# A change to a kernel

A Trainium2 kernel in raw Bass. Each change is traced through the code before it is run; then its result is given, and at the end why.

## The inputs

From the reference program:

~~~python
D_MODEL = 1024
BATCH = 1
SEQ = 256
DEPTH = 2
HEAD_DIM = 64
N_HEADS = 4
BRANCH_WIDTH = N_HEADS * HEAD_DIM
N_BRANCHES = 4
Q_BLOCK = 128
RMS_EPS = 1e-6
DSW_PATTERNS = ((128, 1), (512, 4), (2048, 16))
MLA_Q_RANK = 192
MLA_KV_RANK = 128
MLA_NOPE_DIM = 64
MLA_ROPE_DIM = 32
MLA_V_DIM = 64
ROPE_THETA = 10000.0
NSA_CMP_BLOCK = 32
NSA_CMP_STRIDE = 16
NSA_CMP_HIDDEN = 128
NSA_SEL_BLOCK = 64
NSA_TOP_N = 16
NSA_WINDOW = 512
NSA_KV_DIM = 64
NSA_FORCE_SCORE = 1e9
N_ALIBI_HEADS = 8
D_IN = sum(w for _, w in IN_SPLITS)
N_MIXERS = 2
N_ATTN_LAYERS = (DEPTH + 1) // 2
N_RWKV_LAYERS = DEPTH // 2
DA_HEADS = 8
DA_HEAD_DIM = D_MODEL // (2 * DA_HEADS)
DA_QBLOCK = 128
RMS_EPS_2 = 1e-5
RW_HEAD = 64
RW_HEADS = D_MODEL // RW_HEAD
RW_DECAY_LORA = max(32, int(round(1.8 * D_MODEL ** 0.5 / 32)) * 32)
RW_AAA_LORA = max(32, int(round(1.8 * D_MODEL ** 0.5 / 32)) * 32)
RW_MV_LORA = max(32, int(round(1.3 * D_MODEL ** 0.5 / 32)) * 32)
RW_GN_EPS = 64e-5
MOE_GROUPS = 4
def setup_inputs(seed=0):
    out = dict(first_inputs(seed))
    for name, value in second_inputs(seed + 1).items():
        if name != "x":
            out[name + "_2"] = value
    return out
def setup_inputs(seed=0):
    import zlib
    import numpy as np
    out = dict(_drawn_inputs(seed))
    spreads = {}
    factors = {'mla_q_norm': 7.563,
     'mla_kv_norm': 4.418,
     'nsa_b1': 8.0,
     'nsa_b2': 6.786,
     'b_merge': 8.0,
     'attn_subln_g_2': 6.259,
     'rw_w1_2': 8.0,
     'rw_w2_2': 8.0,
     'rw_a0_2': 5.66,
     'rw_k_k_2': 8.0,
     'rw_k_a_2': 7.034,
     'rw_lnx_g_2': 22.492,
     'rw_lnx_b_2': 24.318,
     'moe_rg_b_2': 8.0,
     'moe_re_b_2': 8.0}
    for name, (base, spread) in spreads.items():
        noise = np.random.default_rng([zlib.crc32(name.encode()), seed]).standard_normal(out[name].shape)
        drawn = base * np.exp(spread * noise) if base else spread * noise
        out[name] = __import__('jax').numpy.asarray(drawn.astype(out[name].dtype))
    for name, factor in factors.items():
        out[name] = (out[name] * factor).astype(out[name].dtype)
    return out
~~~

## The kernel

This version passes the check below. Parts that the changes do not touch are left out, as marked.

~~~python
import math
from contextlib import ExitStack
import numpy as np
import concourse.bass as bass
from concourse import mybir
F = mybir.dt.float32
ALU = mybir.AluOpType
ACT = mybir.ActivationFunctionType
AX = mybir.AxisListType.X
ADD, SUB, MUL, MAX, MIN = ALU.add, ALU.subtract, ALU.mult, ALU.max, ALU.min
P = 128
S = 256
D = 1024
NT = 2
KT = 8
L1 = 2
RING = 4
MORE = 4
# ... lines 19 to 36 left out
        for tt in range(NT):
# ... lines 38 to 40 left out
    per_tile("bc", np.stack([np.where(dist >= 0, -sl_c[h] * dist, NEG) for h in HORD]))
# ... lines 42 to 47 left out
    for tt in range(NT):
# ... lines 49 to 117 left out
        self.tiles, self.of = tiles, {}
        self.restart()
    def restart(self):
        self.next, self.free, self.held = 0, [()] * len(self.tiles), set()
# ... lines 122 to 127 left out
        old, self.free[i] = self.free[i], free
        self.of[name] = i
        return self.tiles[i], old
    def last(self, name):
        self.of[name] = len(self.tiles) - 1
# ... lines 133 to 135 left out
class Chunks:
    def __init__(self, sems):
        self.sems, self.at = sems, {}
    def landed(self, name):
        k, _, count = self.at.get(name, (0, None, 16))
        return self.sems[k], count
# ... lines 142 to 145 left out
def bc(ap, shape):
    return ap.to_broadcast(shape)
# ... lines 148 to 157 left out
def wcols(ap, kt, w):
    return ap[:, 0:kt * w].rearrange("p (k n) -> p k n", k=kt)
def memory(nc, T, out, ctx):
    m = Memory()
    tabs = tables()
    def sb(name, w, parts=P):
# ... lines 164 to 167 left out
    m.dve, m.act, m.pool, m.pe = Done(sem("dve_done")), Done(sem("act_done")), Done(sem("pool_done")), Done(sem("pe_done"))
    m.engines = (m.dve, m.act, m.pool, m.pe)
    m.ps = Slots([ctx.enter_context(nc.psum_tensor(f"ps{i}", [P, 1024], F))[:, :] for i in range(4)])
# ... lines 171 to 176 left out
    m.hb = sb("hb", 2 * D).rearrange("p (t d) -> p t d", t=NT)
    m.hT = sb("hT", 2 * D).rearrange("p (k s) -> p k s", k=KT)
# ... lines 179 to 182 left out
    def carve(w):
        a = arena[:, at[0]:at[0] + w]
        at[0] += w
        assert at[0] <= 21900, at[0]
        return a
# ... lines 188 to 196 left out
    m.idn = tab["idn"]
# ... lines 198 to 202 left out
    def vcol(name, k=0, parts=slice(0, P)):
        return m.vec[parts, VO[name] + k:VO[name] + k + 1]
    def rrow(name, w, off=0):
        return m.row[:, RO[name] + off:RO[name] + off + w]
    def sml(name, w):
        if name not in m.small_at:
            if m.small_next + w > 256:
                m.small_next = 0
            m.small_at[name] = m.small_next
            m.small_next += w
        o = m.small_at[name]
        return m.small[:, o:o + w]
    m.vcol, m.rrow, m.sml, m.VO = vcol, rrow, sml, VO
# ... lines 216 to 226 left out
    f.qT, f.kT = (carve(512).rearrange("p (j s) -> p j s", j=2) for _ in range(2))
    f.v = carve(512).rearrange("p (t n) -> p t n", t=NT)
    f.tmp = carve(1024)
# ... lines 230 to 234 left out
    f.sgates = [a.rearrange("p a b -> p (a b)") for a in (m.mT, m.hb, m.lnr)] + [arena[:, b0:b0 + 2048]]
# ... lines 236 to 241 left out
    f.qk, f.rp = (carve(512).rearrange("p (u n) -> p u n", u=16) for _ in range(2))
# ... lines 243 to 252 left out
    d = m.diff = Memory()
    d.qT, d.kT = (carve(2048).rearrange("p (h s) -> p h s", h=8) for _ in range(2))
    d.v, d.o = (carve(2048).rearrange("p (t n) -> p t n", t=NT) for _ in range(2))
# ... lines 256 to 262 stand in the diff
    e.gates, e.sel, e.pos = (carve(64).rearrange("p (t n) -> p t n", t=NT) for _ in range(3))
    e.flag, e.flag2 = (carve(16).bitcast(mybir.dt.int32) for _ in range(2))
    e.pad = carve(1)
# ... lines 266 to 271 left out
    e.hid = [m.hb[:, a, :] for a in range(2)]
    e.x2 = m.hb[:, 0, 0:512].rearrange("p (k e n) -> p k e n", k=KT, e=2)
    e.gu2, e.yb2 = m.hb[:, 0, 512:1024], m.hb[:, 1, 0:512]
    e.hs2, e.sg2 = (m.hb[:, 1, 512 + 256 * i:768 + 256 * i].rearrange("p (k a n) -> p k a n", k=4, a=2) for i in range(2))
# ... lines 276 to 289 left out
    r.rT, r.kT, r.kk, r.aT, r.Lc = (big() for _ in range(5))
# ... lines 291 to 302 left out
    r.S = [None, r.st.rearrange("p k n -> p (k n)"), tab["cz1"][:, 0:512], tab["cz1"][:, 512:1024]]
    return m
def tensor_program(t, m):
    pe, act, dve, pool = m.pe, m.act, m.dve, m.pool
    tab, idn, hT, x = m.tab, m.idn, m.hT, m.x
    ps = m.ps
    ps.restart()
    def mm(lst, name=None):
        for n, (o, l, r, first, last) in enumerate(lst):
            i = t.matmul(o, l, r, start=first, stop=last, skip_group_check=True)
            if n == len(lst) - 1:
                i.then_inc(*pe.one(name))
# ... lines 315 to 319 left out
    def tr(lst, name=None):
        for n, (o, a, e) in enumerate(lst):
            i = t.transpose(o, a, e)
            if n == len(lst) - 1:
                i.then_inc(*pe.one(name))
    def tile(name, *free):
        p, old = ps.take(name, *free)
        for engine, done in old:
            t.wait_ge(*engine(done))
        return p
    def proj_T(w, rhs, nk, outs):
        return [(o, w[:, k, c], rhs[:, k, :], k == 0, k == nk - 1) for o, c in outs for k in range(nk)]
    def proj_tok(lhs, w, nk, o, c):
        return [(o[i], lhs[:, k, i * P:(i + 1) * P], w[:, k, c], k == 0, k == nk - 1) for i in range(NT) for k in range(nk)]
# ... lines 334 to 362 left out
    def first_layer(l):
        f, L = m.first, f"l{l} "
        qT, kT, v, gates = f.qT, f.kT, f.v, []
# ... lines 366 to 368 left out
        def tok_major(name, wn, w, kw, c0, *free):
            p = tile(L + name, *free)
            o = p.rearrange("p (t n) -> p t n", t=NT)
            t.wait_ge(*m.w.landed(L + wn))
            mm(proj_tok(hT, wcols(m.w(L + wn), KT, kw), KT, [o[:, i, 0:w] for i in range(NT)], slice(c0, c0 + w)), L + name)
        def heads_T(name, wn, kw, c0, n, *free):
            p = tile(L + name, *free)
            t.wait_ge(*m.w.landed(L + wn))
            mm(proj_T(wcols(m.w(L + wn), KT, kw), hT, KT,
                      [(p[:, i * 256:(i + 1) * 256], slice(c0 + i * P, c0 + (i + 1) * P)) for i in range(2 * n)]), L + name)
        def fill(n=2):
            for _ in range(n):
# ... lines 381 to 385 left out
                t.wait_ge(*m.w.landed(wn))
                mm(proj_T(w, hT, KT, [(p[:, n_ * 256:(n_ + 1) * 256], slice((2 * (g % 2) + n_) * P, (2 * (g % 2) + n_ + 1) * P))
                                      for n_ in range(2)]), name)
        def score_qk(q, k):
            def go(p, i):
                SL = P * (i + 1)
                return [(p[:, hh * 512 + j * SL:hh * 512 + (j + 1) * SL], q[64 * hh:64 * hh + 64, j, i * P:(i + 1) * P],
                         k(hh, j)[:, 0:SL], True, True) for j in range(2) for hh in range(2)]
# ... lines 394 to 399 left out
        def merge(b):
            wn = L + f"branch{b}"
            w = wcols(m.w(wn), 2, D)
            for half in range(2):
                name = L + f"merge{b}{half}"
                p = tile(name, (dve, name + " out"))
                t.wait_ge(*m.w.landed(wn))
# ... lines 407 to 414 left out
        lst = proj_tok(hT, wcols(m.w(L + "in1"), KT, 512), KT, [o[:, i, :] for i in range(NT)], slice(0, 512))
        t.wait_ge(*m.w.landed(L + "in1"))
# ... lines 417 to 436 left out
        t.wait_ge(*dve(L + "b cq normed"))
# ... lines 438 to 443 left out
        lst = []
# ... lines 445 to 455 left out
        lst = []
# ... lines 457 to 480 left out
        t.wait_ge(*m.w.landed(L + "in4"))
        lst = [(p[:, 0:256], wv[:, k, 0:128], hT[:, k, :], k == 0, k == 7) for k in range(KT)]
# ... lines 483 to 490 left out
        lst = []
# ... lines 492 to 504 left out
        t.wait_ge(*m.w.landed(L + "nsa1"))
# ... lines 506 to 518 left out
        lst = [(p[64 * hh:64 * hh + 64, 0:32], m.w2n[l][:, 0, :], f.hid[:, 0, :], True, True) for hh in range(2)]
# ... lines 520 to 544 left out
        for s in range(2):
            w = S - s * P
            p = tile(L + f"d z{s}", (dve, L + f"d z{s}"))
            t.wait_ge(*act(L + "d kT"))
# ... lines 549 to 557 left out
        sp, lst = f.sp, []
# ... lines 559 to 569 left out
        lst = []
        for i in range(NT):
            for u, h in enumerate(HORD):
# ... lines 573 to 583 left out
        for i in range(NT):
            p = tile(L + f"out{i}", (dve, L + f"x{i}"))
            ws = [wcols(m.w(L + f"wout{half}"), KT, 512) for half in range(2)]
            for half in range(2):
                t.wait_ge(*m.w.landed(L + f"wout{half}"))
            for part in range(2):
                t.wait_ge(*dve(L + f"merged{part}"))
                lst = [(p[:, 512 * half:512 * half + 512], m.mT[:, k, i * P:(i + 1) * P], ws[half][:, k, :], k == 0, k == KT - 1)
                       for half in range(2) for k in range(4 * part, 4 * part + 4)]
                mm(lst, L + f"out{i}" if part else None)
    def final_norm(i):
# ... lines 595 to 613 stand in the diff
            t.wait_ge(*dve(f"{n} ln{i}"))
            tr([(p[:, k * P:(k + 1) * P], x[:, i, k * P:(k + 1) * P], idn) for k in range(KT)], name)
            p = tile(f"moe{l} route{i}", (dve, f"moe{l} logits{i}"))
            t.wait_ge(*act(name + " out a"))
            t.wait_ge(*dve(name + " out b"))
            mm([(p[:, 0:36], hT[:, k, i * P:(i + 1) * P], m.rw36[:, l, k, :], k == 0, k == KT - 1) for k in range(KT)], f"moe{l} route{i}")
# ... lines 620 to 646 stand in the diff
                 d.kT[64 * cc:64 * cc + 64, 2 * g + hl, 0:SL], True, True) for hl in range(2) for cc in range(2)], n)
        def back(g, i):
            n = f"da{g}{i} "
            a = (d.Sb, d.S2)[g % 2][i][:, 0:2 * P * (i + 1)]
            p = tile(n + "tr", (act, n + "pt"))
            t.wait_ge(*dve(n + "a"))
            tr([(p[:, c * P:(c + 1) * P], a[:, c * P:(c + 1) * P], idn) for c in range(2 * (i + 1))], n + "tr")
            p = tile(n + "pv", (act, n + "o"))
            t.wait_ge(*act(n + "pt"))
            lst = []
            for hl in range(2):
                for s in range(i + 1):
# ... lines 659 to 689 stand in the diff
        p = ps.last(M + "count")
        for i in range(NT):
            t.wait_ge(*dve(M + f"sel{i}"))
# ... lines 693 to 697 left out
        psum = ps.tiles
# ... lines 699 to 702 left out
        def gates_T(buf, name):
            tr([(buf[:, (2 * q + i) * P:(2 * q + i + 1) * P], e.og[q][:, i * P:(i + 1) * P], idn)
# ... lines 705 to 711 left out
        for half in range(2):
# ... lines 713 to 715 left out
        for pr in range(E // 2):
# ... lines 717 to 723 left out
            with t.If(many != 0):
                most = t.value_load(e.flag2[0:1, pr:pr + 1], min_val=0, max_val=1)
                with t.If(most != 0):
                    t.wait_ge(*dve(N + "all in"))
                    t.wait_ge(*act(N + "all in"))
                    for w in wg:
                        t.wait_ge(*m.w.landed(w))
# ... lines 731 to 741 left out
                    for w in wd:
                        t.wait_ge(*m.w.landed(w))
# ... lines 744 to 759 left out
                with t.Else():
# ... lines 761 to 772 left out
                    for q in range(4):
                        t.wait_ge(*m.w.landed(wg[q]))
# ... lines 775 to 782 left out
                    for q in range(2):
                        t.wait_ge(*m.w.landed(wd[q]))
# ... lines 785 to 796 left out
            with t.Else():
# ... lines 798 to 807 left out
                for q in range(4):
                    t.wait_ge(*m.w.landed(wg[q]))
# ... lines 810 to 817 left out
                for q in range(2):
                    t.wait_ge(*m.w.landed(wd[q]))
# ... lines 820 to 832 left out
        ps.free = [((dve, M + "experts"), (act, M + "experts"))] * 4
# ... lines 834 to 836 left out
    def rwkv():
        r = m.rw
        B = blocks(m)
        for half, n in enumerate(("rw in0", "rw in1")):
# ... lines 841 to 843 left out
        def proj(name, ready, src):
            for half in range(2):
                n = f"rw {name}{half}"
                p = tile(n, (act, n))
                t.wait_ge(*m.w.landed(n))
# ... lines 849 to 855 left out
        t.wait_ge(*m.w.landed("rw lora1"))
# ... lines 857 to 860 left out
        for base, n_ in ((0, "lw"), (64, "aT")):
            for half in range(2):
# ... lines 863 to 865 left out
                t.wait_ge(*m.w.landed("rw lora2"))
# ... lines 867 to 876 left out
        lst = [(p[:, 0:256], lv[:, k, 128:256], r.xb[:, k, :], k == 0, k == 7) for k in range(KT)]
        lst += [(p[0:32, 256:512], lv[:, k, 256:288], r.xb[:, k, :], k == 0, k == 7) for k in range(KT)]
        mm(lst, "rw g")
        ln = r.xx[:, 0:2, :]
        for n0 in range(0, 4, 2):
            p = tile(f"rw kk{n0}", (dve, f"rw kk{n0} out"))
            t.wait_ge(*dve("rw ln"))
# ... lines 884 to 892 left out
        t.wait_ge(*dve("rw rk"))
        mm([(p[:, i * 512 + 2 * k:i * 512 + 2 * k + 2], r.xa[:, k, i * P:(i + 1) * P], tab["hnd"], True, True)
            for i in range(NT) for k in range(KT)], "rw bon")
        def values(half):
            n = f"rw v{half}"
            p = tile(n, (act, n))
            o3 = p.rearrange("p (t n) -> p t n", t=NT)
            t.wait_ge(*m.w.landed(n))
# ... lines 901 to 926 left out
        t.wait_ge(*dve("rw kk out"))
# ... lines 928 to 1004 left out
        def chunk_own(i):
            name, d = f"rw{i} y0", B[i]
            p = tile(name, (act, name))
            mm([(blk_of(p, c, u), blk_of(d["rk"], c, at_(u)), blk_of(r.vt[:, i, :], c, u), u % 8 == 0, False)
# ... lines 1009 to 1018 left out
        def seen(i, chunks):
            name = f"rw{i} y1"
            p = tile(name, (dve, name))
            t.wait_ge(*dve(f"rw{i} R"))
            for c in chunks:
                t.wait_ge(*dve(f"rw S{2 * i + c}"))
            mm([(blk_of(p, c, 8 * a + k), r.rT[64 * a:64 * a + 64, k, i * P + 64 * c:i * P + 64 * c + 64],
                 blk_of(r.S[2 * i + c], a, k), True, True) for k in range(KT) for c in chunks for a in range(2)], name)
# ... lines 1027 to 1029 left out
        reads(1)
        scan(2)
        chunk_own(1)
# ... lines 1033 to 1046 stand in the diff
        first_layer(l)
    diff_attention()
    moe(0)
    rwkv()
    moe(1)
def blocks(m):
    r, B = m.rw, []
    for i in range(NT):
        slot = m.ring[m.spare[i]]
        d = {"P": slot[:, 0:2048], "rb": slot[:, 2048:3072], "rk": slot[:, 3072:4096], "Q": flat(m.mT if i else r.Lc),
             "Nm": flat(m.hT)[:, 1024 * i:1024 * i + 1024], "Dm": r.own[3 * i], "E": r.own[3 * i + 1], "ak": r.own[3 * i + 2],
             "mv": m.hb[:, i, :]}
# ... lines 1059 to 1065 left out
def vector_program(v, m):
    pe, act, dve, pool = m.pe, m.act, m.dve, m.pool
    tab, x, ps, sml, vcol, rrow = m.tab, m.x, m.ps, m.sml, m.vcol, m.rrow
# ... lines 1069 to 1071 left out
    def tt(o, a, b, op, name=None):
        after_own()
        v.tensor_tensor(o, a, b, op).then_inc(*dve.one(name))
    def ts(o, a, s1, s2, op0, op1, name=None):
        after_own()
        if op1 is None:
            v.tensor_scalar(o, a, s1, None, op0).then_inc(*dve.one(name))
        else:
            v.tensor_scalar(o, a, s1, s2, op0, op1).then_inc(*dve.one(name))
# ... lines 1081 to 1083 left out
    def red(o, a, op, name=None):
        after_own()
        v.tensor_reduce(o, a, AX, op).then_inc(*dve.one(name))
    def rec(o, a, name=None):
        after_own()
        v.reciprocal(o, a).then_inc(*dve.one(name))
# ... lines 1090 to 1092 left out
    def ms(o, val, name=None):
        after_own()
        v.memset(o, val).then_inc(*dve.one(name))
    def norm_in(l, i):
        n = f"norm{l}{i}"
        ss = sml(n, 1)
# ... lines 1099 to 1103 left out
        v.wait_ge(*act(n + " rms"))
# ... lines 1105 to 1111 left out
    def scores(n, T, p, Sb, SL, scale, bias, guard):
        s_ = Sb[:, 0:4 * SL]
        v.wait_ge(*pe(T + " score" + n))
# ... lines 1115 to 1143 left out
    def first_layer(l):
        f, L = m.first, f"l{l} "
        y, gate, tmp = f.y, f.gate, f.tmp
# ... lines 1147 to 1174 left out
        cq, cT, qk, rp = f.cq, f.cT, f.qk, f.rp
        v.wait_ge(*pe(L + "b c"))
        cp(cq, two(ps(L + "b c"), 352), L + "b cq")
        ss = sml(L + "b ss", 4)
# ... lines 1179 to 1181 left out
        v.wait_ge(*act(L + "b rms"))
# ... lines 1183 to 1255 left out
        o4 = f.ob.rearrange("p t (h n) -> p (t h) n", h=4)
# ... lines 1257 to 1292 left out
        for s in range(2):
            w = S - s * P
            v.wait_ge(*act(L + f"d ln{s}"))
# ... lines 1296 to 1318 left out
    def final_norm(i):
        n = f"fn{i}"
        ss = sml(n, 1)
        v.wait_ge(*pe(f"l1 out{i}"))
        tt(x[:, i, :], x[:, i, :], ps(f"l1 out{i}"), ADD, f"l1 x{i}")
        v.wait_ge(*act(n + " sq"))
        ts(ss, ss, 1.0 / D, 1e-6, MUL, ADD, n + " ms")
        v.wait_ge(*act(n + " rms"))
        rec(ss, ss)
        v.wait_ge(m.rows_landed, 16)
        stt(x[:, i, :], x[:, i, :], ss, m.lnr[:, 0, :], MUL, MUL, n + " x")
        v.wait_ge(*pe(n))
        cp(m.hT[:, 4:8, i * P:(i + 1) * P], ps(n)[:, 512:1024].rearrange("p (k s) -> p k s", k=4), n + " out b")
    def layer_norm(n, src, rows, tiles, name):
        ss = {i: sml(f"{n} ss{i}", 2) for i in tiles}
        for i in tiles:
            stt(x[:, i, :], x[:, i, :], ALPHA, src(i), MUL, ADD, f"{n} x{i}")
        for i in tiles:
            v.wait_ge(*act(f"{n} sum{i}"))
            ts(ss[i][:, 0:1], ss[i][:, 0:1], -1.0 / D, None, MUL, None, f"{n} mean{i}")
        for i in tiles:
            v.wait_ge(*act(f"{n} sq{i}"))
            ts(ss[i][:, 1:2], ss[i][:, 1:2], 1.0 / D, 1e-5, MUL, ADD, f"{n} var{i}")
        for i in tiles:
            v.wait_ge(*act(f"{n} std{i}"))
            rec(ss[i][:, 1:2], ss[i][:, 1:2])
# ... lines 1345 to 1360 stand in the diff
        cp(dst[:, 4:8, i * P:(i + 1) * P], ps(f"{n} oT{i}")[:, 512:1024].rearrange("p (k s) -> p k s", k=4), f"{n} oT{i} out b")
    def diff_attention():
        d = m.diff
        lam = sml("da lam", 4)
        for i in range(NT):
            final_norm(i)
        for n in range(2):
            tt(d.tmp[:, 0:64], rrow("lam", 64, 128 * n), rrow("lam", 64, 128 * n + 64), MUL)
            red(lam[:, n:n + 1], d.tmp[:, 0:64], ADD, "da lam" if n else None)
# ... lines 1370 to 1376 stand in the diff
            if g > 1:
                v.wait_ge(*pe(f"da{g - 2}{i} tr"))
            scores("", n, ps(f"da{g}{i} score"), (d.Sb, d.S2)[g % 2][i], P * (i + 1), 0.125, tab[f"cz{i}"], False)
        def back(g, i):
            n, SL = f"da{g}{i}", P * (i + 1)
            Sb, Pb = (d.Sb, d.S2)[g % 2][i], (d.Pb, d.P2)[g % 2][i]
            ri = sums("", n, False)
            ts(ri[:, 2:4], ri[:, 2:4], d.lneg, None, MUL, None)
# ... lines 1385 to 1413 stand in the diff
        mx, ix, m1, m2 = (a[:, i:i + 1] for a in (e.mx, e.ix, e.m1, e.m2))
        gl, el = lo[:, 0:4], lo[:, 4:36]
        def first_of(dst, val, rising, top):
            stt(eq, val, top, rising, ALU.is_ge, MUL)
            red(ix, eq, MAX)
            ts(dst, eq, ix, None, ALU.is_equal, None)
        v.wait_ge(*pe(M + f"route{i}"))
        tt(lo, ps(M + f"route{i}")[:, 0:36], rrow("mb", 36, 36 * l), ADD, M + f"logits{i}")
        red(mx, gl, MAX)
        g4, oh = eq[:, 0:4], e.g_oh[:, i]
        stt(g4, gl, mx, tab["rog"], ALU.is_ge, MUL)
        red(ix, g4, MAX)
        ts(oh, g4, ix, NEG, ALU.is_lt, MUL)
        tt(em.rearrange("p (g n) -> p g n", g=4), el.rearrange("p (g n) -> p g n", g=4), bc(oh.unsqueeze(2), [P, 4, 8]), ADD)
        red(m1, em, MAX)
        first_of(e.k1[:, i], em, tab["roe"], m1)
        stt(e2, e.k1[:, i], 2 * NEG, em, MUL, ADD)
        red(m2, e2, MAX)
        first_of(e.k2[:, i], e2, tab["roe"], m2)
        tt(e.sel[:, i], e.k1[:, i], e.k2[:, i], ADD, M + f"sel{i}")
    def gate_in(l):
        e, M = m.moe, f"moe{l} "
        tt(e.ex[:, :, 0:4], e.lo[:, :, 0:4], bc(e.mx.unsqueeze(2), [P, 2, 4]), SUB)
# ... lines 1437 to 1563 left out
    def rwkv():
        r = m.rw
        hT, xx, kT, kk, aT, Lc, lw, rT = m.hT, r.xx, r.kT, r.kk, r.aT, r.Lc, r.lw, r.rT
# ... lines 1567 to 1582 left out
        v.wait_ge(*act("rw kk"))
# ... lines 1584 to 1597 left out
        ln = xx[:, 0:2, :]
        v.wait_ge(*pe("rw norm"))
        ts(ln, two(ps("rw norm"), 256), 1e-24, None, MAX, None, "rw norm")
        v.wait_ge(*act("rw ln"))
        rec(ln, ln, "rw ln")
        kk4 = kk.rearrange("p (h n) s -> p n h s", h=2)
        for n0 in range(0, 4, 2):
            v.wait_ge(*pe(f"rw kk{n0}"))
# ... lines 1606 to 1628 left out
        def add(i, n, dst):
            v.wait_ge(*pe(f"rw{i} {n}"))
            tt(B[i][dst], B[i][dst], ps(f"rw{i} {n}"), ADD, f"rw{i} {n} out")
# ... lines 1632 to 1636 left out
        for step in (1, 2, 3):
# ... lines 1638 to 1659 left out
        def norm_ops(i):
# ... lines 1661 to 1665 left out
            def spread():
                ts(va, va, 1.0 / 64, 64e-5, MUL, ADD, n + " ms")
                v.wait_ge(*act(n + " rms"))
# ... lines 1669 to 1672 left out
            return [lambda: red(mu, h16, ADD), lambda: ts(mu, mu, 1.0 / 64, None, MUL, None), lambda: tt(h16, h16, wide(mu), SUB),
                    lambda: tt(sq, y, y, MUL), lambda: red(va, s16, ADD), spread, lambda: tt(h16, h16, wide(va), MUL), times_g,
                    lambda: tt(y, y, m.lnr[:, 1, :], ADD, f"rw rows{i}"),
                    lambda: tt(s16, vt.rearrange("p (h n) -> p h n", h=16), wide(r.bon[:, i, :]), MUL),
                    lambda: tt(y, y, sq, ADD), lambda: tt(y, y, gt, MUL, n + " normed")]
        norms = [norm_ops(i) for i in range(NT)]
        def decayed(c, src):
            tt(r.S[c + 1].rearrange("p (k n) -> p k n", k=KT), src.rearrange("p (k n) -> p k n", k=KT),
               bc(r.pc[:, :, c:c + 1], [P, KT, 64]), MUL, f"rw S{c + 1}")
# ... lines 1682 to 1691 left out
        def seen(i, rows):
            y4 = m.hb[rows, i, :].rearrange("p (k a n) -> p a k n", k=KT, a=2)
            v.wait_ge(*pe(f"rw{i} y1"))
            v.wait_ge(*act(f"rw{i} y0"))
            tt(y4, y4, ps(f"rw{i} y1")[rows].rearrange("p (a k n) -> p a k n", a=2, k=KT), ADD, f"rw{i} y1")
        v.wait_ge(*act("rw0 G"))
        decayed(0, B[0]["G"][:, 0:512])
        reads(0)
        state(1)
# ... lines 1701 to 1715 stand in the diff
        first_layer(l)
    diff_attention()
    moe(0)
    rwkv()
    moe(1)
def scalar_program(s, m):
    pe, act, dve = m.pe, m.act, m.dve
    T, tab, x, ps, sml, vcol = m.T, m.tab, m.x, m.ps, m.sml, m.vcol
# ... lines 1724 to 1726 left out
    def fn(o, a, f, name=None, bias=None, scale=1.0, acc=None):
        after_own()
        k = {"scale": scale}
        if bias is not None:
            k["bias"] = bias
        if acc is not None:
            k["accum_out"] = acc
        s.activation(o, a, f, **k).then_inc(*act.one(name))
    def cp(o, a, name=None):
        after_own()
        s.activation(o, a, ACT.Copy).then_inc(*act.one(name))
    def norm_in(l, i):
        n = f"norm{l}{i}"
        ss = sml(n, 1)
        if l:
            s.wait_ge(*dve(f"l0 x{i}"))
        fn(m.hb[:, i, :], x[:, i, :], ACT.Square, n + " sq", acc=ss)
        s.wait_ge(*dve(n + " ms"))
# ... lines 1745 to 1747 left out
        for k in range(4):
            fn(m.hT[:, k, i * P:(i + 1) * P], p[:, k * P:(k + 1) * P], ACT.Copy, n + " out a" if k == 3 else None,
               scale=vcol("norm_g", 8 * l + k))
# ... lines 1751 to 1756 left out
    def tile_out(name, dst, i):
        s.wait_ge(*pe(name))
        cp(dst[:, 0:4, i * P:(i + 1) * P], ps(name)[:, 0:512].rearrange("p (k s) -> p k s", k=4), name + " out a")
    def first_layer(l):
        f, L, gates = m.first, f"l{l} ", []
        tmp = f.tmp
# ... lines 1763 to 1781 left out
        def powers(T, was):
            for i in (1, 0):
                if was:
                    s.wait_ge(*pe(f"{was} tr{i}"))
                exps(str(i), T, m.Sb[i], m.Pb[i], P * (i + 1))
        def turned(T):
            for i in (1, 0):
                s.wait_ge(*pe(f"{T} tr{i}"))
# ... lines 1790 to 1801 left out
        cq, ss = f.cq, sml(L + "b ss", 4)
# ... lines 1803 to 1806 left out
        s.wait_ge(*dve(L + "b ms"))
# ... lines 1808 to 1813 left out
        s.wait_ge(*pe(L + "b qk"))
# ... lines 1815 to 1837 left out
        for i in (1, 0):
            s.wait_ge(*pe(L + f"s tr{i}"))
            exps(str(i), L + "n", m.Sb[i], m.Pb[i], 32)
        heads_out("d q", ((f.qT, "d qT"),))
        for i in (1, 0):
            s.wait_ge(*pe(L + f"n tr{i}"))
# ... lines 1844 to 1850 left out
        for i in range(2):
            s.wait_ge(*dve(L + f"d abs{i}"))
            fn(lg[i], lg[i], ACT.Exp, scale=-1.0)
        for i in range(2):
            fn(lg[i], lg[i], ACT.Ln, L + f"d ln{i}", bias=1.0)
# ... lines 1856 to 1865 left out
    def final_norm(i):
        n, ss = f"fn{i}", sml(f"fn{i}", 1)
        s.wait_ge(*dve(f"l1 x{i}"))
        fn(m.hb[:, i, :], x[:, i, :], ACT.Square, n + " sq", acc=ss)
        s.wait_ge(*dve(n + " ms"))
        fn(ss, ss, ACT.Sqrt, n + " rms")
        tile_out(n, m.hT, i)
    def layer_norm(n, tiles):
        ss = {i: sml(f"{n} ss{i}", 2) for i in tiles}
        for i in tiles:
            s.wait_ge(*dve(f"{n} x{i}"))
            fn(m.hb[:, i, :], x[:, i, :], ACT.Copy, f"{n} sum{i}", acc=ss[i][:, 0:1])
        for i in tiles:
            s.wait_ge(*dve(f"{n} mean{i}"))
            fn(m.hb[:, i, :], x[:, i, :], ACT.Square, f"{n} sq{i}", bias=ss[i][:, 0:1], acc=ss[i][:, 1:2])
# ... lines 1881 to 1891 stand in the diff
        d, lam = m.diff, sml("da lam", 4)
        for i in range(NT):
            final_norm(i)
        s.wait_ge(*dve("da lam"))
        fn(lam[:, 0:2], lam[:, 0:2], ACT.Exp, "da lam")
        units = [(g, i) for g in range(4) for i in (1, 0)]
        def qk_out(name, dst, half):
            n = f"da {name}{half}"
            s.wait_ge(*pe(n))
            cp(dst[:, 4 * half:4 * half + 4, :], ps(n).rearrange("p (h s) -> p h s", h=4), n)
        def v_out(half):
            n = f"da v{half}"
            s.wait_ge(*pe(n))
            cp(d.v[:, :, 512 * half:512 * half + 512], ps(n).rearrange("p (t n) -> p t n", t=NT), n)
        def front(g, i):
            if g > 1:
                s.wait_ge(*dve(f"da{g - 2}{i} p read"))
            exps("", f"da{g}{i}", (d.Sb, d.S2)[g % 2][i], (d.Pb, d.P2)[g % 2][i], P * (i + 1))
        def back(g, i):
            n = f"da{g}{i} "
            s.wait_ge(*pe(n + "tr"))
# ... lines 1913 to 1939 stand in the diff
        g4 = e.ex[:, :, 0:4]
        s.wait_ge(*dve(M + "gates in"))
# ... lines 1942 to 1948 left out
        def last(o, a, count, name):
            after_own()
            s.activation(o, a, ACT.Copy).then_inc(*act.to(count, name))
# ... lines 1952 to 2003 left out
    def rwkv():
# ... lines 2005 to 2029 left out
        ln, sg = r.xx[:, 0:2, :], r.xx[:, 2:4, :]
# ... lines 2031 to 2046 left out
        for half in range(2):
# ... lines 2048 to 2050 left out
        def out(i, n, dst, mark=" out"):
            s.wait_ge(*pe(f"rw{i} {n}"))
            cp(dst, ps(f"rw{i} {n}"), f"rw{i} {n}{mark}")
        def powers(i, step):
            s.wait_ge(*pe(f"rw{i} pw{step} d"))
# ... lines 2056 to 2083 left out
            cp(B[i]["G"][:, 0:w], ps(f"rw{i} G")[:, 0:w], f"rw{i} G")
        for i in range(NT):
            out(i, "y0", m.hb[:, i, :], "")
# ... lines 2087 to 2098 stand in the diff
    s.wait_ge(m.consts_landed, 32)
    s.wait_ge(m.x_landed, 16)
    for l in range(L1):
# ... lines 2102 to 2109 left out
def gpsimd_program(g, m):
    pe, act, dve, pool = m.pe, m.act, m.dve, m.pool
    def rows(i):
# ... lines 2113 to 2121 left out
    rows(0)
    g.wait_ge(*dve("fn1 x"))
    rows(1)
    for l in range(2):
# ... lines 2126 to 2133 left out
        if l == 0:
            g.wait_ge(*dve(M + "end"))
            rows(4)
            for i in range(NT):
                d = blocks(m)[i]
                for src, dst in (("n", "Y"), ("d", "X")):
# ... lines 2140 to 2142 left out
                    g.tensor_tensor(u3(d[dst]), u3(d[src]), bc(m.tab["i64"].unsqueeze(1), [P, 16, 64]), ADD).then_inc(
# ... lines 2144 to 2146 left out
def sync_program(y, m):
    T, pe, act, dve = m.T, m.pe, m.act, m.dve
    ring, count, free = list(m.ring) + m.moe.lent, [0] * (RING + MORE), [None] * (RING + MORE)
# ... lines 2150 to 2156 left out
        free[k] = ((pe, freed),)
# ... lines 2158 to 2221 left out
        for half in range(2):
# ... lines 2223 to 2226 left out
    for half in range(2):
# ... lines 2228 to 2242 left out
    for half in range(2):
# ... lines 2244 to 2247 left out
    for half in range(2):
        cols(f"rw r{half}", wr[0], 512 * half, 512, f"rw r{half}")
    for half in range(2):
# ... lines 2251 to 2253 left out
        free[k] = ((pe, "rw bulk"),)
        order.append(k)
    for half in range(2):
        cols(f"rw wo{half}", T["rw_w_o_2"][0], 512 * half, 512, "rw out1")
    experts(1, "rw end")
def program(nc, T, out):
    with ExitStack() as ctx:
# ... lines 2261 to 2263 left out
        for _ in range(2):
# ... lines 2265 to 2281 left out
        def _(eng):
            tensor_program(eng, m)
        @block.vector
# ... lines 2285 to 2292 stand in the diff
        out[n] = o
        o += w
    return out
def row_layout():
    o, out = 0, {}
    for n, w in _ROWS:
# ... lines 2299 to 2302 left out
def packed(a, widths):
    lead, (k, n) = a.shape[:-2], a.shape[-2:]
    a = a.reshape(-1, k // P, P, n).transpose(0, 2, 1, 3)
    out, o = [], 0
    for w in widths:
        out.append(a[:, :, :, o:o + w].reshape(len(a), P, -1))
        o += w
    assert o == n
    return np.concatenate(out, axis=2).reshape(*lead, P, -1)
def layout(i):
    def colmaj(a):
        return np.ascontiguousarray(a.reshape(-1, P).T)
    tabs = tables()
    qn = np.zeros((L1, 256), np.float32)
    qn[:, :192] = i["mla_q_norm"]
    v = {
        "norm_g": colmaj(i["norm_g"]), "qn": colmaj(qn), "kvn": colmaj(i["mla_kv_norm"]), "nb1": colmaj(i["nsa_b1"]),
# ... lines 2320 to 2328 stand in the diff
    rows = np.tile(np.concatenate([r[n] for n, _ in _ROWS])[None], (P, 1))
    pairs = [(i["final_norm_g"], i["final_norm_g"])]
    pairs += [(i["ln1_g_2"][0], i["ln1_b_2"][0]), (i["ln2_g_2"][0], i["ln2_b_2"][0]), (i["ln1_g_2"][1], i["ln1_b_2"][1]),
# ... lines 2332 to 2334 left out
    arrays = {
        "x": i["x"], "vecs": vecs, "rows": rows, "lrows": lrows,
# ... lines 2337 to 2339 left out
        "pos": i["nsa_pos"].transpose(0, 1, 3, 2).reshape(L1, P, 32),
# ... lines 2341 to 2350 left out
    for n in ("moe_w_gu_2", "moe_w_down_2"):
        a = i[n].reshape(2, E // 2, 2, -1, P, D)
        arrays[n] = a.transpose(0, 1, 4, 3, 2, 5).reshape(2, E // 2, P, -1)
# ... lines 2354 to 2364 left out
~~~

## The check

Each version is built for the chip and then run in the instruction-level simulator with its race detector on. The run must end, and the outputs must be finite and agree with the reference within bounds. A version can fail by a data race, a semaphore race, a deadlock, NaN or inf, wrong values, a read of memory that it has not written, or a refusal by the build. The simulator fills memory that was never written with NaN and refuses most reads of bytes that still belong to an earlier tile.

## Change 1, to the kernel above

~~~diff
--- before.py
+++ after.py
@@ -256,7 +256,7 @@
     d.oT = carve(2048).rearrange("p (k s) -> p k s", k=KT)
     d.Sb, d.Pb, d.PTb = ([carve(512), carve(1024)] for _ in range(3))
     d.S2, d.P2 = ([carve(512), carve(1024)] for _ in range(2))
-    d.tmp, d.lneg, d.sub = carve(256), carve(1), carve(128)
+    d.tmp, d.lneg, d.sub = carve(256), carve(1), carve(1)
     at[0] = 0
     e = m.moe = Memory()
     e.acc = m.mT.rearrange("p k s -> p (k s)").rearrange("p (t d) -> p t d", t=NT)
@@ -595,19 +595,21 @@
         p = tile(f"fn{i}", (act, f"fn{i} out a"), (dve, f"fn{i} out b"))
         t.wait_ge(*dve(f"fn{i} x"))
         tr([(p[:, k * P:(k + 1) * P], x[:, i, k * P:(k + 1) * P], idn) for k in range(KT)], f"fn{i}")
-    def out_proj(n, l, srcT, parts):
-        for i, part in parts:
-            part()
-            p = tile(f"{n} out{i}", (dve, f"{n} ln{i}"))
-            ps.held.add(ps.of[f"{n} out{i}"])
+    def product(n, srcT, i, part, ks):
+        name = f"{n} out{i}"
+        if ks[0] == 0:
+            tile(name, (dve, f"{n} ln{i}"))
+            ps.held.add(ps.of[name])
             for half in range(2):
                 t.wait_ge(*m.w.landed(f"{n} wo{half}"))
-            t.wait_ge(*act(f"{n} oT{i} out a"))
-            t.wait_ge(*dve(f"{n} oT{i} out b"))
-            mm([(p[:, 512 * half:512 * half + 512], srcT[:, k, i * P:(i + 1) * P], wcols(m.w(f"{n} wo{half}"), KT, 512)[:, k, :],
-                 k == 0, k == KT - 1) for half in range(2) for k in range(KT)], f"{n} out{i}")
+        p = ps(name)
+        t.wait_ge(*act(part + " out a"))
+        t.wait_ge(*dve(part + " out b"))
+        mm([(p[:, 512 * half:512 * half + 512], srcT[:, k, i * P:(i + 1) * P], wcols(m.w(f"{n} wo{half}"), KT, 512)[:, k, :],
+             k == 0, k == KT - 1) for half in range(2) for k in ks], name if ks[-1] == KT - 1 else None)
+    def join(n, l, tiles):
         pe.name(f"{n} end")
-        for i, _ in parts:
+        for i in tiles:
             ps.held.discard(ps.of[f"{n} out{i}"])
             name = f"{n} xT{i}"
             p = tile(name, (act, name + " out a"), (dve, name + " out b"))
@@ -620,27 +622,29 @@
     def diff_attention():
         d = m.diff
         units = [(g, i) for g in range(4) for i in (1, 0)]
-        def proj_qk(name, half):
+        def opened(n, part, *free):
+            if part == 0:
+                tile(n, *free)
+                ps.held.add(ps.of[n])
+                t.wait_ge(*m.w.landed(n))
+            else:
+                ps.held.discard(ps.of[n])
+            return ps(n)
+        def proj_qk(name, half, part):
             n = f"da {name}{half}"
-            p = tile(n, (act, n))
-            t.wait_ge(*m.w.landed(n))
-            mm(proj_T(wcols(m.w(n), KT, 512), hT, KT, [(p[:, c * 256:(c + 1) * 256], slice(c * P, (c + 1) * P)) for c in range(4)]), n)
-        def proj_v(half, behind=None):
+            p = opened(n, part, (act, n))
+            mm(proj_T(wcols(m.w(n), KT, 512), hT, KT, [(p[:, c * 256:(c + 1) * 256], slice(c * P, (c + 1) * P))
+                                                       for c in (2 * part, 2 * part + 1)]), n if part else None)
+        def proj_v(half, i):
             n = f"da v{half}"
-            p = tile(n, (act, n))
-            o3 = p.rearrange("p (t n) -> p t n", t=NT)
-            lst = proj_tok(hT, wcols(m.w(n), KT, 512), KT, [o3[:, i, :] for i in range(NT)], slice(0, 512))
-            t.wait_ge(*m.w.landed(n))
-            for i in range(NT):
-                if i and behind:
-                    behind()
-                t.wait_ge(*act(f"fn{i} out a"))
-                t.wait_ge(*dve(f"fn{i} out b"))
-                mm(lst[KT * i:KT * i + KT], n if i else None)
+            p = opened(n, i, (act, n))
+            t.wait_ge(*act(f"fn{i} out a"))
+            t.wait_ge(*dve(f"fn{i} out b"))
+            mm([(p[:, i * 512:(i + 1) * 512], hT[:, k, i * P:(i + 1) * P], wcols(m.w(n), KT, 512)[:, k, :], k == 0, k == KT - 1)
+                for k in range(KT)], n if i else None)
         def score(g, i):
             SL, n = P * (i + 1), f"da{g}{i} score"
             p = tile(n, (dve, f"da{g}{i} sc"))
-            ps.held.add(ps.of[n])
             t.wait_ge(*act(f"da q{g // 2}"))
             t.wait_ge(*act(f"da k{g // 2}"))
             mm([(p[:, cc * 512 + hl * SL:cc * 512 + (hl + 1) * SL], d.qT[64 * cc:64 * cc + 64, 2 * g + hl, i * P:(i + 1) * P],
@@ -659,31 +663,50 @@
                     c, h = hl * (i + 1) + s, 2 * g + hl
                     lst.append((p[:, hl * P:(hl + 1) * P], d.PTb[i][:, c * P:(c + 1) * P], d.v[:, s, h * P:(h + 1) * P], s == 0, s == i))
             mm(lst, n + "pv")
+        def oT(i, half):
+            name = f"da oT{i}{half}"
+            p = tile(name, (act, name + " out a"), (dve, name + " out b"))
+            t.wait_ge(*dve(f"da o{i}{half} normed"))
+            tr([(p[:, k * P:(k + 1) * P], d.o[:, i, (4 * half + k) * P:(4 * half + k + 1) * P], idn) for k in range(4)], name)
+        def out(i, half):
+            product("da", d.oT, i, f"da oT{i}{half}", range(4 * half, 4 * half + 4))
         final_norm(0)
-        proj_v(0, lambda: final_norm(1))
-        proj_qk("q", 0)
-        proj_qk("k", 0)
+        proj_v(0, 0)
+        final_norm(1)
+        proj_v(0, 1)
+        for name in "qk":
+            for part in range(2):
+                proj_qk(name, 0, part)
         score(*units[0])
-        among = {1: lambda: proj_qk("q", 1), 2: lambda: proj_qk("k", 1), 3: lambda: proj_v(1)}
-        for n, un in enumerate(units):
-            if n in among:
-                among[n]()
-            if n + 1 < len(units):
-                score(*units[n + 1])
-            ps.held.discard(ps.of[f"da{un[0]}{un[1]} score"])
-            if n > 1:
-                back(*units[n - 2])
-        back(*units[-2])
-        def part(i):
-            def go():
-                name = f"da oT{i}"
-                p = tile(name, (act, name + " out a"), (dve, name + " out b"))
-                t.wait_ge(*dve(f"da o{i} normed"))
-                tr([(p[:, k * P:(k + 1) * P], d.o[:, i, k * P:(k + 1) * P], idn) for k in range(KT)], name)
-                if i:
-                    back(*units[-1])
-            return go
-        out_proj("da", 0, d.oT, [(i, part(i)) for i in (1, 0)])
+        proj_qk("q", 1, 0)
+        score(*units[1])
+        proj_qk("q", 1, 1)
+        score(*units[2])
+        back(*units[0])
+        proj_qk("k", 1, 0)
+        back(*units[1])
+        score(*units[3])
+        proj_qk("k", 1, 1)
+        back(*units[2])
+        proj_v(1, 0)
+        score(*units[4])
+        back(*units[3])
+        proj_v(1, 1)
+        score(*units[5])
+        oT(1, 0)
+        back(*units[4])
+        score(*units[6])
+        out(1, 0)
+        back(*units[5])
+        score(*units[7])
+        oT(0, 0)
+        back(*units[6])
+        out(0, 0)
+        back(*units[7])
+        for i in (1, 0):
+            oT(i, 1)
+            out(i, 1)
+        join("da", 0, (1, 0))
     def moe(l):
         e, M = m.moe, f"moe{l} "
         sel = e.sel
@@ -1033,14 +1056,13 @@
         pe.name("rw bulk")
         seen(0, (1,))
         seen(1, (0, 1))
-        def part(i):
-            def go():
-                name = f"rw oT{i}"
-                p = tile(name, (act, name + " out a"), (dve, name + " out b"))
-                t.wait_ge(*dve(f"rw o{i} normed"))
-                tr([(p[:, k * P:(k + 1) * P], m.hb[:, i, k * P:(k + 1) * P], idn) for k in range(KT)], name)
-            return go
-        out_proj("rw", 1, r.kT, [(i, part(i)) for i in range(NT)])
+        for i in range(NT):
+            name = f"rw oT{i}"
+            p = tile(name, (act, name + " out a"), (dve, name + " out b"))
+            t.wait_ge(*dve(f"rw o{i} normed"))
+            tr([(p[:, k * P:(k + 1) * P], m.hb[:, i, k * P:(k + 1) * P], idn) for k in range(KT)], name)
+            product("rw", r.kT, i, name, range(KT))
+        join("rw", 1, range(NT))
     t.wait_ge(m.consts_landed, 32)
     t.wait_ge(m.x_landed, 16)
     for l in range(L1):
@@ -1345,16 +1367,14 @@
             v.wait_ge(m.rows_landed, 16 * (rows + 1))
             stt(x[:, i, :], x[:, i, :], ss[i][:, 0:1], m.lnr[:, 0, :], ADD, MUL)
             stt(x[:, i, :], x[:, i, :], ss[i][:, 1:2], m.lnr[:, 1, :], MUL, ADD, name(i))
-    def out_proj(n, l, rows, parts):
-        for _, part in parts:
-            part()
+    def join(n, l, rows, tiles):
         dve.name(f"{n} end")
-        for i, _ in parts:
+        for i in tiles:
             v.wait_ge(*pe(f"{n} out{i}"))
             layer_norm(f"{n}{i}", lambda _: ps(f"{n} out{i}"), rows, (i,), lambda i: f"{n} ln{i}")
             v.wait_ge(*pe(f"{n} xT{i}"))
             cp(m.hT[:, 4:8, i * P:(i + 1) * P], ps(f"{n} xT{i}")[:, 512:1024].rearrange("p (k s) -> p k s", k=4), f"{n} xT{i} out b")
-        for i, _ in parts:
+        for i in tiles:
             route(l, i)
     def oT_out(n, dst, i):
         v.wait_ge(*pe(f"{n} oT{i}"))
@@ -1370,7 +1390,7 @@
         v.wait_ge(*act("da lam"))
         tt(lam[:, 2:3], lam[:, 1:2], lam[:, 0:1], SUB)
         ts(d.lneg, lam[:, 2:3], 0.2, None, SUB, None)
-        ts(d.sub, rrow("subln", 128), 0.8, None, MUL, None)
+        ts(d.sub, vcol("subln"), 0.8, None, MUL, None, "da sub")
         units = [(g, i) for g in range(4) for i in (1, 0)]
         def front(g, i):
             n = f"da{g}{i}"
@@ -1385,29 +1405,46 @@
             tt(Sb[:, 0:4 * SL].rearrange("p (u n) -> p u n", u=4), Pb[:, 0:4 * SL].rearrange("p (u n) -> p u n", u=4),
                bc(ri.unsqueeze(2), [P, 4, SL]), MUL, n + " p read")
             tt(Sb[:, 0:2 * SL], Sb[:, 0:2 * SL], Sb[:, 2 * SL:4 * SL], ADD, n + " a")
-        for n, un in enumerate(units):
-            front(*un)
-            if n > 1:
-                back(*units[n - 2])
-        back(*units[-2])
-        def part(i):
-            def go():
-                o8 = d.o[:, i, :].rearrange("p (h n) -> p h n", h=8)
-                h8 = m.hb[:, i, :].rearrange("p (h n) -> p h n", h=8)
-                ss = sml(f"da o{i}", 8)
-                v.wait_ge(*act(f"da3{i} o"))
-                tt(h8, o8, o8, MUL)
-                red(ss, h8, ADD)
-                ts(ss, ss, 1.0 / 128, 1e-5, MUL, ADD, f"da o{i} ms")
-                v.wait_ge(*act(f"da o{i} rms"))
-                rec(ss, ss)
-                tt(o8, o8, bc(ss.unsqueeze(2), [P, 8, 128]), MUL)
-                tt(o8, o8, bc(d.sub.unsqueeze(1), [P, 8, 128]), MUL, f"da o{i} normed")
-                oT_out("da", d.oT, i)
-                if i:
-                    back(*units[-1])
-            return go
-        out_proj("da", 0, 1, [(i, part(i)) for i in (1, 0)])
+        def heads(i, half, a):
+            return a[:, i, 512 * half:512 * half + 512].rearrange("p (h n) -> p h n", h=4)
+        def squares(i, half):
+            o4, h4, ss = heads(i, half, d.o), heads(i, half, m.hb), sml(f"da o{i}{half}", 4)
+            v.wait_ge(*act(f"da{2 * half + 1}{i} o"))
+            tt(h4, o4, o4, MUL)
+            red(ss, h4, ADD)
+            ts(ss, ss, 1.0 / 128, 1e-5, MUL, ADD, f"da o{i}{half} ms")
+        def normed(i, half):
+            o4, ss = heads(i, half, d.o), sml(f"da o{i}{half}", 4)
+            v.wait_ge(*act(f"da o{i}{half} rms"))
+            rec(ss, ss)
+            tt(o4, o4, bc(ss.unsqueeze(2), [P, 4, 128]), MUL, f"da o{i}{half} normed")
+        def oT_half(i, half):
+            n = f"da oT{i}{half}"
+            v.wait_ge(*pe(n))
+            ts(d.oT[:, 4 * half + 2:4 * half + 4, i * P:(i + 1) * P], ps(n)[:, 256:512].rearrange("p (k s) -> p k s", k=2), d.sub, None,
+               MUL, None, n + " out b")
+        for n in range(4):
+            front(*units[n])
+            back(*units[n])
+        squares(1, 0)
+        normed(1, 0)
+        front(*units[4])
+        squares(0, 0)
+        back(*units[4])
+        normed(0, 0)
+        front(*units[5])
+        oT_half(1, 0)
+        front(*units[6])
+        back(*units[5])
+        back(*units[6])
+        front(*units[7])
+        oT_half(0, 0)
+        back(*units[7])
+        for i in (1, 0):
+            squares(i, 1)
+            normed(i, 1)
+            oT_half(i, 1)
+        join("da", 0, 1, (1, 0))
     def route(l, i):
         e, M = m.moe, f"moe{l} "
         lo, eq, em, e2 = e.lo[:, i], e.eq[:, i], e.em[:, i], e.e2[:, i]
@@ -1701,15 +1738,13 @@
         reads(1)
         state(2)
         seen(0, slice(64, P))
-        def part(i):
-            def go():
-                if i:
-                    seen(1, slice(0, P))
-                for step in norms[i]:
-                    step()
-                oT_out("rw", r.kT, i)
-            return go
-        out_proj("rw", 1, 4, [(i, part(i)) for i in range(NT)])
+        for i in range(NT):
+            if i:
+                seen(1, slice(0, P))
+            for step in norms[i]:
+                step()
+            oT_out("rw", r.kT, i)
+        join("rw", 1, 4, range(NT))
     v.wait_ge(m.consts_landed, 32)
     v.wait_ge(m.x_landed, 16)
     for l in range(L1):
@@ -1881,11 +1916,9 @@
         for i in tiles:
             s.wait_ge(*dve(f"{n} var{i}"))
             fn(ss[i][:, 1:2], ss[i][:, 1:2], ACT.Sqrt, f"{n} std{i}")
-    def out_proj(n, parts):
-        for _, part in parts:
-            part()
+    def join(n, tiles):
         act.name(f"{n} end")
-        for i, _ in parts:
+        for i in tiles:
             layer_norm(f"{n}{i}", (i,))
             tile_out(f"{n} xT{i}", m.hT, i)
     def diff_attention():
@@ -1913,27 +1946,47 @@
             cp(d.PTb[i][:, 0:2 * P * (i + 1)], ps(n + "tr")[:, 0:2 * P * (i + 1)], n + "pt")
             s.wait_ge(*pe(n + "pv"))
             cp(d.o[:, i, 2 * g * P:(2 * g + 2) * P], ps(n + "pv")[:, 0:256], n + "o")
-        among = {1: lambda: qk_out("q", d.qT, 1), 2: lambda: qk_out("k", d.kT, 1), 3: lambda: v_out(1)}
+        def rms(i, half):
+            ss = sml(f"da o{i}{half}", 4)
+            s.wait_ge(*dve(f"da o{i}{half} ms"))
+            fn(ss, ss, ACT.Sqrt, f"da o{i}{half} rms")
+        def oT_half(i, half):
+            n = f"da oT{i}{half}"
+            s.wait_ge(*pe(n))
+            fn(d.oT[:, 4 * half:4 * half + 2, i * P:(i + 1) * P], ps(n)[:, 0:256].rearrange("p (k s) -> p k s", k=2), ACT.Copy,
+               n + " out a", scale=d.sub)
         v_out(0)
         qk_out("q", d.qT, 0)
         qk_out("k", d.kT, 0)
-        for n, un in enumerate(units):
-            if n in among:
-                among[n]()
-            front(*un)
-            if n > 1:
-                back(*units[n - 2])
-        back(*units[-2])
-        def part(i):
-            def go():
-                ss = sml(f"da o{i}", 8)
-                s.wait_ge(*dve(f"da o{i} ms"))
-                fn(ss, ss, ACT.Sqrt, f"da o{i} rms")
-                tile_out(f"da oT{i}", d.oT, i)
-                if i:
-                    back(*units[-1])
-            return go
-        out_proj("da", [(i, part(i)) for i in (1, 0)])
+        front(*units[0])
+        front(*units[1])
+        qk_out("q", d.qT, 1)
+        back(*units[0])
+        front(*units[2])
+        back(*units[1])
+        front(*units[3])
+        qk_out("k", d.kT, 1)
+        back(*units[2])
+        rms(1, 0)
+        back(*units[3])
+        front(*units[4])
+        rms(0, 0)
+        v_out(1)
+        s.wait_ge(*dve("da sub"))
+        oT_half(1, 0)
+        back(*units[4])
+        front(*units[5])
+        front(*units[6])
+        back(*units[5])
+        oT_half(0, 0)
+        back(*units[6])
+        front(*units[7])
+        rms(1, 1)
+        back(*units[7])
+        oT_half(1, 1)
+        rms(0, 1)
+        oT_half(0, 1)
+        join("da", (1, 0))
     def moe(l):
         e, M = m.moe, f"moe{l} "
         psum = ps.tiles
@@ -2087,12 +2140,10 @@
         def rms(i):
             s.wait_ge(*dve(f"rw o{i} ms"))
             fn(r.va[i], r.va[i], ACT.Sqrt, f"rw o{i} rms")
-        def part(i):
-            def go():
-                rms(i)
-                tile_out(f"rw oT{i}", r.kT, i)
-            return go
-        out_proj("rw", [(i, part(i)) for i in range(NT)])
+        for i in range(NT):
+            rms(i)
+            tile_out(f"rw oT{i}", r.kT, i)
+        join("rw", range(NT))
     s.dma_start(x, T["x"].rearrange("b (t p) d -> p (b t) d", p=P)).then_inc(m.x_landed, 16)
     s.dma_start(m.tcom, T["tcom"]).then_inc(m.consts_landed, 16)
     s.dma_start(m.vec, T["vecs"]).then_inc(m.consts_landed, 16)
@@ -2285,8 +2336,8 @@
         def _(eng):
             vector_program(eng, m)
 _VECS = (("norm_g", 16), ("qn", 4), ("kvn", 2), ("nb1", 4), ("nb2", 2), ("bm", 64), ("mu", 48), ("w0", 8), ("a0", 8),
-         ("kk", 8), ("ka", 8), ("rk", 8))
-_ROWS = (("subln", 128), ("lam", 256), ("mb", 72), ("nb2v", 128))
+         ("kk", 8), ("ka", 8), ("rk", 8), ("subln", 1))
+_ROWS = (("lam", 256), ("mb", 72), ("nb2v", 128))
 def vec_layout():
     o, out = 0, {}
     for n, w in _VECS:
@@ -2320,9 +2371,10 @@
         "nb2": colmaj(np.concatenate([i["nsa_b2"][:, 0], i["nsa_b2"][:, 0]], axis=1)), "bm": colmaj(i["b_merge"]),
         "mu": colmaj(i["rw_mu_2"]), "w0": colmaj(i["rw_w0_2"]), "a0": colmaj(i["rw_a0_2"]), "kk": colmaj(i["rw_k_k_2"]),
         "ka": colmaj(i["rw_k_a_2"]), "rk": colmaj(i["rw_r_k_2"]),
+        "subln": colmaj(i["attn_subln_g_2"]),
     }
     r = {
-        "subln": i["attn_subln_g_2"].reshape(-1), "lam": i["attn_lambda_2"].reshape(-1),
+        "lam": i["attn_lambda_2"].reshape(-1),
         "mb": np.concatenate([i["moe_rg_b_2"], i["moe_re_b_2"]], axis=1).reshape(-1), "nb2v": i["nsa_b2"][:, 1].reshape(-1),
     }
     vecs = np.concatenate([v[n] for n, _ in _VECS], axis=1)
~~~

### Trace

1. The hunks in order.
- `d.sub` shrinks from 128 columns to 1.
- Tensor `out_proj` becomes `product` (K may be split over two calls) plus `join`.
- Tensor `diff_attention` gets `opened`, two-part projections, unheld scores, half-width `oT(i, half)` and a hand-written order.
- The rwkv tail calls `product` and `join` on all three compute engines.
- Vector gains `squares`, `normed` and `oT_half`. `d.sub` comes from `vcol("subln")`.
- Scalar gains `rms` and `oT_half`, the latter with `scale=d.sub`.
- `subln` moves from `_ROWS` to `_VECS`.

2. Does the gain keep its meaning? `colmaj` turns 128 values into a [128, 1] column. Each transposed chunk of `d.o` is one head of 128 dims, so after `tr` the partition is the dim inside the head. Multiplying by `0.8*subln` per partition after the transpose equals the old free-axis multiply before it. `vecs` is covered by `consts_landed` 32, which vector waits for at its start. Scalar waits `dve("da sub")` before its first use. The name is set by the `ts` that writes `d.sub`. The widths of `m.vec` and `m.row` are in left-out lines; only `VO`/`RO` lookups are printed. An SBUF fp32 [P, 1] operand is legal as an ACTIVATE scale and as a Vector pointer scalar.

3. PSUM slots, supposing that `take` goes round and skips held ones (its body is left out): fn0 0, v0 1, fn1 2, q0 3, k0 0, score u0 1, q1 2, score u1 3, score u2 0, u0 tr/pv 1/2, k1 3, u1 tr/pv 0/1, score u3 2, u2 tr/pv 3/0, v1 1, score u4 2, u3 tr/pv 3/0, score u5 1, oT10 2, u4 tr/pv 3/0, score u6 1, out1 2 (held), u5 tr/pv 3/0, score u7 1, oT00 3, u6 tr/pv 0/1, out0 3 (held), u7 tr/pv 0/1, oT11 0, oT01 1. At most two slots are held at once.

4. Can unheld scores deadlock? The first risky trip is u1 tr on slot 0, which waits for `da11 sc`. Vector reaches front u2 after back u1, which needs only exps u1, and PE issued score u2 before back u0. This moves. Score u5 on slot 1 waits `act da v1`; scalar first does back u3, front u4 and `rms(0,0)`. That `rms` needs `squares(0,0)`, which needs `da10 o` from back u3 and sits after front u4 on vector; score u4 is already issued. This moves too.

5. Middle trip: out1 on slot 2 waits `da oT10 out b`. Vector does it after front u5, and score u5 precedes it on PE. u5 tr waits for `da20 a`; vector needs front u6 first, and score u6 came before `out(1, 0)`. u6 pv on slot 1 waits for `da30 sc`: vector's front u7 follows back u6, which does not need u6 pv. Last trip: u7 pv needs `da30 pt`, behind scalar `rms(1,1)`, behind vector `squares(1,1)`, which needs `da31 o` from back u6. No cycle is found, given weights that land. The sync frees are mostly left out; the names `da out1` and `da out0` stay at the last partial products.

6. Do split accumulations survive? `out(1, 0)` starts each bank with k = 0 and ends at k = 3 without the stop flag; `out(1, 1)` continues with k = 4..7 and `start` false. The slot is held in `ps.held` between, so no other matmul clears its bits. The Trainium skill's PSUM page says `first_mm` clears the bits in its bank and quadrant, and the stop flag has no effect. In `proj_qk`, c = 0, 1 fill bank 0 and c = 2, 3 bank 1, each group complete before the next start. The sum is right.

7. SBUF reuse. Vector front with g > 1 waits for `da{g-2}{i} tr` before rewriting `Sb`/`S2`; scalar front waits for `p read` before rewriting P. `PTb[i]` is rewritten only after scalar waited for the earlier pv. `d.v` columns 512: are written by `v_out(1)` before scalar back u4, and u4 pv waits for u4 pt. `normed(i, 0)` touches columns 0:512 while scalar writes 512:1024 later; disjoint. `squares` scratches `m.hb`, whose earlier scalar writer was waited for through fn rms. The `sml` need is four times 4, the old two times 8.

8. The new evacuation is the remaining place. `oT` writes `p[:, k * P:(k + 1) * P]` for k = 0..3, columns 0..511: 2048 bytes, exactly the first bank of the [P, 1024] tile. Scalar then reads `ps(n)[:, 0:256]`, vector reads `ps(n)[:, 256:512]`. Bytes are disjoint, but both are in one bank and all four quadrants. The old `tile_out`/`oT_out` pair read 0:512 and 512:1024, separate banks.

9. Does anything order those two reads? Scalar `oT_half`: `s.wait_ge(*pe(n))`, then the activation. Vector `oT_half`: `v.wait_ge(*pe(n))`, then `ts`. Neither waits for the other's `out a` or `out b`; only PE waits for both. For (1, 1), vector goes straight from `normed` to this wait, while scalar comes from back u7 and stands at the same increment. Both are released by one transpose completion and start together. For (0, 1) the same happens, with scalar coming from `rms(0, 1)`.

10. Is read against read enough? The Trainium skill's PSUM page states that any two different engines among the three on one bank and quadrant collide, reads against reads included, disjoint columns too, and colliding readers mostly get wrong data. Its rule is to guard by bank, not by address. These reads break it. Whether the simulator's detector counts a pair of reads is not shown by any printed line.

11. Weighing: order, slots, accumulation and values all close. The one open fault is the unordered scalar and vector access to one PSUM bank in `oT_half`, met first at `da oT10` and most tightly at `da oT11`. The forecast is a bank conflict, with real doubt because both sides are reads. Should it pass, the split accumulation in held slots is closed by `ps.held.add(ps.of[name])`.

Verdict before the run: it fails with a data race (chance of passing: 48 in 100).

### Result

The version failed with a data race.

~~~text
PsumBankConflict: PSUM bank conflict (core 0): DVE READ(ps2) and the earlier Activation READ(ps2) both use PSUM bank 4, partitions 0-31, and nothing orders them: the earlier instruction is Activation instruction #297 and engine DVE is only synchronized with Activation instructions through #296.
Prior Instruction I-1418 : ACT Activation wait:S[act_done]>=293 out=[dt.float32@arena_set+8320:[[21900, 128], [256, 2], [1, 128]]] in=[dt.float32@ps2_set:[[1024, 128], [1, 256]], 0, dt.float32@arena_set+18177:[[21900, 128], [1, 1]], 0] func=ActivationFunctionType.Copy  update:S[act_done]++1
Current Instruction I-24302 : DVE TensorScalarPtr wait:S[dve_done]>=387 out=[dt.float32@arena_set+8832:[[21900, 128], [256, 2], [1, 128]]] in=[dt.float32@ps2_set+256:[[1024, 128], [1, 256]], dt.float32@arena_set+18177:[[21900, 128], [1, 1]]] op0=AluOpType.mult reverse0=False op1=AluOpType.bypass reverse1=False apply_transpose=False is_tensor_scalar_addr=False is_scalar_tensor_tensor=False is_tensor_tensor_scan=False negate_second_output=False  update:S[dve_done]++1
~~~

## Trying a fix

Steps 8 to 10 found it: ps2 is slot 2, whose first bank is PSUM bank 4; arena offsets 8320 and 8832 are the `d.oT` halves for i = 1, half 0, so the pair is `da oT10`. Activation #297 is unordered with DVE. A repair gives each reader its own bank.

~~~diff
--- before.py
+++ after.py
@@ -668,5 +668,6 @@
             p = tile(name, (act, name + " out a"), (dve, name + " out b"))
             t.wait_ge(*dve(f"da o{i}{half} normed"))
-            tr([(p[:, k * P:(k + 1) * P], d.o[:, i, (4 * half + k) * P:(4 * half + k + 1) * P], idn) for k in range(4)], name)
+            tr([(p[:, (k + k // 2 * 2) * P:(k + k // 2 * 2 + 1) * P], d.o[:, i, (4 * half + k) * P:(4 * half + k + 1) * P], idn)
+                for k in range(4)], name)
         def out(i, half):
             product("da", d.oT, i, f"da oT{i}{half}", range(4 * half, 4 * half + 4))
@@ -1422,5 +1423,5 @@
             n = f"da oT{i}{half}"
             v.wait_ge(*pe(n))
-            ts(d.oT[:, 4 * half + 2:4 * half + 4, i * P:(i + 1) * P], ps(n)[:, 256:512].rearrange("p (k s) -> p k s", k=2), d.sub, None,
+            ts(d.oT[:, 4 * half + 2:4 * half + 4, i * P:(i + 1) * P], ps(n)[:, 512:768].rearrange("p (k s) -> p k s", k=2), d.sub, None,
                MUL, None, n + " out b")
         for n in range(4):
~~~

Chunks 0 and 1 stay at columns 0 to 255; chunks 2 and 3 move to 512 to 767, the second bank of the same [P, 1024] tile. Scalar and vector then read different banks for all four `oT` tiles, with no new wait, slot or increment. The slot already waits for both readers before reuse. The remaining risk is a later fault that the first one hid, in left-out sync frees or the tail, which weighs modestly. Chance of passing: 85 in 100.

The patched version passed the check.

The run confirms that separate banks clear the conflict and that no second fault shows in the simulator; the patched version was not run on a chip. The patch cures the fault: it adds no wait, keeps the two reads free to overlap and gives up no part of the change. The risk that the forecast saw in left-out sync frees did not appear.

## Why change 1 failed

The rule that decides the case is on the Trainium skill's PSUM page: two engines on one bank and quadrant must be ordered, two reads included, whatever the columns. Before the change, the full-width transposes let the two readers split the tile at column 512, a bank boundary.

On a chip, reads that overlap in time would raise `PSUM_COLLISION` and mostly return wrong data, by that page; the overlap itself is not run.

The trace in hindsight. The forecast was right, and steps 8 and 9 decided it. One sentence of step 1 is false, without effect on the forecast: `product` exists only in the tensor program, so the rwkv tail calls it there alone, while `join` is called on all three engines. The slot count of step 3, a supposition because `take` is left out, put `oT10` in slot 2, which agrees with the message. The result settles the doubt of step 10: the checker counts two reads as a conflict. The release "together" of step 9 and "most tightly" of step 11 are timings that no run shows. The clean findings of steps 4 to 7 agree with the patched version, which leaves those orders and waits unchanged; the weight frees in step 5 rested on left-out lines. The trace named no second fault, and the run of the patched version showed none.

To carry over. When a PSUM tile that two engines evacuate in parallel gets a new width or layout, recount which bank each engine's columns fall in; disjoint columns of one bank, in the same quadrant, still need an order, even between two reads.
